# A change to a kernel

A Trainium2 kernel in raw Bass. Each change is traced through the code before it is run; then its result is given, and at the end why.

## The inputs

From the reference program:

~~~python
D_MODEL = 1024
BATCH = 1
SEQ = 512
DEPTH = 1
MIX_WIDTH = D_MODEL
SSM_WIDTH = MIX_WIDTH // 2
SSM_GROUP = 16
SSM_GROUPS = SSM_WIDTH // SSM_GROUP
SSM_STATE = 64
ATTN_WIDTH = MIX_WIDTH - SSM_WIDTH
HEAD_DIM = 64
N_Q_HEADS = ATTN_WIDTH // HEAD_DIM
N_KV_HEADS = 2
Q_PER_KV = N_Q_HEADS // N_KV_HEADS
KV_WIDTH = N_KV_HEADS * HEAD_DIM
IN_WIDTH = SSM_WIDTH + ATTN_WIDTH + 2 * KV_WIDTH
WINDOW = 128
BLOCK = 128
ROPE_DIM = HEAD_DIM // 4
ROPE_THETA = 500000.0
D_FF = -(-8 * D_MODEL // (3 * 256)) * 256
NORM_EPS = 1e-6
DT_MIN = 1e-3
DT_MAX = 1e-1
MASK_VALUE = -1e30
DEPTH_2 = 2
N_MIXERS = 2
N_ATTN_LAYERS = (DEPTH_2 + 1) // 2
N_HGRN_LAYERS = DEPTH_2 // 2
ATTN_HEAD_DIM = 64
ATTN_HEADS = D_MODEL // ATTN_HEAD_DIM
DILATED_PATTERNS = ((128, 1), (512, 4), (2048, 16))
N_GROUPS = len(DILATED_PATTERNS)
ROPE_THETA_2 = 10000.0
HGRN_EXPAND = 128
HGRN_HEADS = D_MODEL // HGRN_EXPAND
HGRN_DK = HGRN_EXPAND
HGRN_DV = D_MODEL // HGRN_HEADS
HGRN_CHUNK = 64
def setup_inputs(seed=0):
    out = dict(first_inputs(seed))
    for name, value in second_inputs(seed + 1).items():
        if name != "x":
            out[name + "_2"] = value
    return out
def setup_inputs(seed=0):
    import zlib
    import numpy as np
    out = dict(_drawn_inputs(seed))
    spreads = {}
    factors = {'ssm_lambda_re': 200.0,
     'b_glu': 5.164,
     'attn_sinks': 7.005,
     'hgrn_norm_g_2': 67.866,
     'lb_logits_2': 8.0,
     'ssm_lambda_im': 35.104,
     'ssm_log_dt': 40.856,
     'ssm_b_re': 48.376,
     'ssm_b_im': 48.768,
     'ssm_c_re': 48.768,
     'ssm_c_im': 48.928}
    for name, (base, spread) in spreads.items():
        noise = np.random.default_rng([zlib.crc32(name.encode()), seed]).standard_normal(out[name].shape)
        drawn = base * np.exp(spread * noise) if base else spread * noise
        out[name] = __import__('jax').numpy.asarray(drawn.astype(out[name].dtype))
    for name, factor in factors.items():
        out[name] = (out[name] * factor).astype(out[name].dtype)
    return out
~~~

## The kernel

This version passes the check below. Parts that the changes do not touch are left out, as marked.

~~~python
from contextlib import ExitStack
import numpy as np
import concourse.bass as bass
from concourse import mybir
P = 128
T = 512
D = 1024
DC = D // P
TB = T // P
HALF = 512
N_PAIR = 16
GW = 32
# ... lines 13 to 25 left out
TWO_PI = 2.0 * np.pi
PI_HI = 6.28125
PI_LO = TWO_PI - PI_HI
PI_IN = 3.1415925
ROUND = 1.5 * 2.0 ** 23
LN2_HI = 0.693359375
LN2_LO = float(np.log(2.0) - 0.693359375)
# ... lines 33 to 38 left out
        self.before = before
# ... lines 40 to 44 left out
def plan():
    rows = [("w_in", 5, 8, [2] * 5), ("w_glu", 2, 4, [4, 4]), ("w_out", 4, 8, [2, 2])]
# ... lines 47 to 54 left out
    stages, slab, tile, s, free = {}, 0, 0, None, {"act": 0, "dve": 0}
    for name, slabs, kc, body in rows:
        s = Stage(name, slab, tile, slabs, kc, body, s, free)
        stages[name] = s
        slab, tile = slab + s.slabs, tile + s.tiles
        free[s.reader] += s.tiles
    return stages
STAGES = plan()
# ... lines 63 to 66 left out
N_GAIN = sum(GAIN_COLS)
def build(nc, w, x_in, gains_in, lam_in, sink_in, b_in, c_in, pos_in, iota_in, const_in, freq_in, mask_in, rope2_in,
# ... lines 69 to 73 left out
    KB = 1024
# ... lines 75 to 81 left out
    BIG_AT = Y_AT + 16 * KB
# ... lines 83 to 106 left out
    b_re = at("b_re", BIG_AT + 56 * KB, [N_PAIR, GW])
    b_im = at("b_im", BIG_AT + 58 * KB, [N_PAIR, GW])
    bb_re = at("bb_re", BIG_AT + 60 * KB, [N_PAIR, GW])
    bb_im = at("bb_im", BIG_AT + 62 * KB, [N_PAIR, GW])
    cos_t = at("cos_t", BIG_AT, [N_PAIR, T])
    sin_t = at("sin_t", BIG_AT + 32 * KB, [N_PAIR, T])
# ... lines 113 to 138 left out
    consts = extra("consts", [4, P])
    ident, swap1, swap2, ones = (consts[:, n, :] for n in range(4))
    ident_b = extra("ident_b", [P], bf16)
    masks = extra("masks", [1536], bf16)
    rope_c = extra("rope_c", [T])
    rope_s = extra("rope_s", [T])
    gains = extra("gains", [N_GAIN])
    lam = extra("lam", [3, N_PAIR])
    par = extra("par", [26, N_PAIR])
    sink = extra("sink", [8])
    eps = extra("eps", [3])
    freq = extra("freq", [1])
# ... lines 151 to 153 left out
    tmp = extra("tmp", [4, T])
    c_re = extra("c_re", [N_PAIR, GW])
    c_im = extra("c_im", [N_PAIR, GW])
    assert used[0] <= nc.sbuf_usable_end, used[0] - nc.sbuf_usable_end
    b_lhs = at("b_lhs", where["sq"], [2, 4, P])
    c_neg = at("c_neg", where["root"], [N_PAIR, GW])
    iota = at("iota", where["tmp"] + 6 * KB, [T])
    pos = at("pos", where["tmp"], [T], i32)
    a_mask = at("a_mask", where["c_re"], [T])
    run_mask = at("run_mask", where["rope_c"], [T])
    stat = at("stat", where["c_im"], [2, 16])
    lbp = at("lbp", where["c_im"] + 256, [6, HG_HEADS])
    start_mask = at("start_mask", where["rope_s"], [T])
# ... lines 167 to 169 left out
    def gain(name, c):
        return gains[:, GAIN_AT[name] + c:GAIN_AT[name] + c + 1]
# ... lines 172 to 183 left out
    XB = counts([("w_in", 8), ("w_glu", 4), ("w_out", 8), ("gate_up", 8), ("attn_in", 8), ("attn_out", 8),
# ... lines 185 to 189 left out
    SUMS = [("pre_mix", 8), ("ssm", 4), ("attn", 4), ("post_mix", 0), ("pre_ffn", 8), ("post_ffn", 0)]
# ... lines 191 to 201 left out
    PR = {name: k for k, name in enumerate(
        ["lr", "dt", "z", "k", "f", "e", "two_k", "em1", "mag", "th", "r", "r_turn", "r_hi", "r_lo", "sin", "sin_half",
         "c1", "am1", "ai", "den", "nr", "ni", "fr", "fi", "t0", "t1"])}
    def sem(name):
        return nc.alloc_semaphore(name)
# ... lines 207 to 209 left out
    tile_done = sem("tile_done")
    tile_free = {e: sem("tile_free_" + e) for e in ("dve", "act")}
    xhi_ready = sem("xhi_ready")
    xlo_ready = sem("xlo_ready")
    y_ready = sem("y_ready")
    merge_ready = sem("merge_ready")
    gate_scaled = sem("gate_scaled")
    silu_ready = sem("silu_ready")
    hid_pre = sem("hid_pre")
    hid_half = sem("hid_half")
    hid_ready = sem("hid_ready")
    sq_ready = sem("sq_ready")
    sq_used = sem("sq_used")
    acc_ready = sem("acc_ready")
    acc_summed = sem("acc_summed")
    root_ready = sem("root_ready")
# ... lines 226 to 231 stand in the diff
    dt_ready = sem("dt_ready")
    turn_ready = sem("turn_ready")
    sines_ready = sem("sines_ready")
    rope_ang = sem("rope_ang")
    rope_ready = sem("rope_ready")
    bb_ready = sem("bb_ready")
    bt_done = sem("bt_done")
    blhs_ready = sem("blhs_ready")
    ang_ready = {e: sem("ang_ready_" + e) for e in ("dve", "pool")}
    ang_used = sem("ang_used")
    bu_done = sem("bu_done")
    bu_free = sem("bu_free")
    scan_ready = sem("scan_ready")
    prod_ready = sem("prod_ready")
    yssm_done = sem("yssm_done")
    pre_gelu = sem("pre_gelu")
# ... lines 248 to 257 left out
    o1t_done = sem("o1t_done")
    h_back = sem("h_back")
    swap_done = sem("swap_done")
    rot_ready = sem("rot_ready")
    vtok_ready = sem("vtok_ready")
    s2_done, max2_ready, p2_ready = sem("s2_done"), sem("max2_ready"), sem("p2_ready")
    p2t_done = sem("p2t_done")
    p2t_dve, p2t_act = sem("p2t_dve"), sem("p2t_act")
    o2_done, o2_ready = sem("o2_done"), sem("o2_ready")
    o2t_done = sem("o2t_done")
    rope2_ready = sem("rope2_ready")
    hm_ready = sem("hm_ready")
    lb_half, lb_exp = sem("lb_half"), sem("lb_exp")
    dec_ready = sem("dec_ready")
    a_done, a_ready = sem("a_done"), sem("a_ready")
    ht_done, ht_ready = sem("ht_done"), sem("ht_ready")
    kv_done, st_ready = sem("kv_done"), sem("st_ready")
# ... lines 275 to 282 stand in the diff
    ROUNDS = [-(-(n1 + 2 * n2) // 4) for _, _, n1, n2 in STEPS2]
    TURNS = np.cumsum([0] + ROUNDS).tolist()
    DVE_TURNS = np.cumsum([0] + [(r + 1) // 2 for r in ROUNDS]).tolist()
    ACT_TURNS = np.cumsum([0] + [r // 2 for r in ROUNDS]).tolist()
    def run(eng, st, body):
        if st.trips == 1:
            body(0, False)
        elif st is LAST:
            with eng.Fori(0, st.trips - 1) as i:
                body(i, False)
            body(st.trips - 1, True)
        else:
            with eng.Fori(0, st.trips) as i:
                body(i, False)
    with nc.Block() as block:
        @block.sync
        def _(sp):
# ... lines 300 to 312 left out
                        sp.dma_start(raw[:, slot, 0:width], part).then_inc(raw_ready[slot], 16)
                with_loop = st.trips > 1
                if with_loop:
                    with sp.Fori(0, st.trips) as i:
                        load(i, False)
                else:
                    load(0, False)
            for c in range(DC):
                sp.wait_ge(result_ready, c + 1)
                sp.dma_start(out[:, c, :], h[:, c, :]).then_inc(out_done, 16)
            sp.wait_ge(out_done, 16 * DC)
        @block.gpsimd
        def _(pool):
            def angle_step(out, src, *how):
                pool.tensor_scalar(out, src, *how)
                pool.drain()
# ... lines 329 to 349 stand in the diff
                    if pr:
                        pool.wait_ge(yssm_done, 4 * pr + n - 3)
                    pool.tensor_tensor(prod[:, n, :], scan[:, part, :], by[:, pr, :], ALU.mult).then_inc(prod_ready, 1)
            for name, event in ACCS:
                plain = name.startswith("mean")
                for c in range(DC):
                    pool.wait_ge(y_ready, YB[event] + c + 1)
                    if plain and c == 1:
                        last = pool.tensor_tensor(acc, y[:, 0, :], y[:, 1, :], ALU.add)
                    elif plain and c:
                        last = pool.tensor_tensor(acc, acc, y[:, c, :], ALU.add)
                    elif not plain:
                        last = pool.tensor_tensor(acc_sq if c else acc, y[:, c, :], y[:, c, :], ALU.mult)
                        if c:
                            pool.drain()
                            last = pool.tensor_tensor(acc, acc, acc_sq, ALU.add)
# ... lines 366 to 369 left out
        def _(pe):
            def slab(st, c, i, xs=None):
                slot, per = (st.slab0 + c) % 2, st.cum[-1]
                pe.wait_ge(wlo_ready, st.slab0 + c + 1 + len(st.body) * i)
                hi, lo = xs or (x_hi, x_lo)
                for m in range(st.body[c]):
                    t0 = st.tile0 + st.cum[c] + m
                    if st.free0 + st.cum[c] + m >= 2:
                        pe.wait_ge(tile_free[st.reader], st.free0 + st.cum[c] + m - 1 + per * i)
                    o = ps[:, t0 % 2, :]
                    for k in range(st.kc):
                        a = (m * st.kc + k) * P
                        pe.matmul(o, w_lo[:, slot, a:a + P], hi[:, k, :], start=k == 0, stop=False)
                        pe.matmul(o, w_hi[:, slot, a:a + P], lo[:, k, :], start=False, stop=False)
                        last = pe.matmul(o, w_hi[:, slot, a:a + P], hi[:, k, :], start=False, stop=k == st.kc - 1)
                    last.then_inc(tile_done, 1)
# ... lines 386 to 388 left out
            def first_slab(st, xs, ready, before, beside):
                slot = st.slab0 % 2
                pe.wait_ge(wlo_ready, st.slab0 + 1)
                hi, lo = xs or (x_hi, x_lo)
                for k in range(st.kc):
                    pe.wait_ge(ready, before + k + 1)
                    for m in range(st.body[0]):
                        if k == 0 and st.free0 + m >= 2:
                            pe.wait_ge(tile_free[st.reader], st.free0 + m - 1)
                        o, a = ps[:, (st.tile0 + m) % 2, :], (m * st.kc + k) * P
                        pe.matmul(o, w_lo[:, slot, a:a + P], hi[:, k, :], start=k == 0, stop=False)
                        pe.matmul(o, w_hi[:, slot, a:a + P], lo[:, k, :], start=False, stop=False)
                        last = pe.matmul(o, w_hi[:, slot, a:a + P], hi[:, k, :], start=False, stop=k == st.kc - 1)
                        if k == st.kc - 1:
                            last.then_inc(tile_done, 1)
                    if beside:
                        beside(k)
            def dense(name, operand=None, xs=None, hid=None, beside=None):
# ... lines 407 to 409 left out
                if st.body[0] > 2:
                    pe.wait_ge(xlo_ready, XB[operand] + st.kc)
                    run(pe, st, lambda i, last: [slab(st, c, i, xs) for c in range(len(st.body))])
                    return
                if operand or hid is not None:
                    first_slab(st, xs, hid_ready if hid is not None else xlo_ready,
                               hid if hid is not None else XB[operand], beside)
                else:
                    slab(st, 0, 0, xs)
                for c in range(1, len(st.body)):
                    slab(st, c, 0, xs)
                with pe.Fori(1, st.trips) as i:
                    for c in range(len(st.body)):
                        slab(st, c, i, xs)
            def feature_sum(name, n):
                for c in range(n):
                    sum_chunk(name, n, c)
            def sum_chunk(name, n, c):
                if SK[name] and c == 0:
                    pe.wait_ge(root_ready, SK[name])
                j = SB[name] + c
                pe.wait_ge(sq_ready, j + 1)
                pe.matmul(ps[:, SUM, :], ones, sq[:, j % 2, :], start=c == 0, stop=c == n - 1).then_inc(sq_used, 1)
            def acc_sum(name):
                pe.wait_ge(root_ready, SK[name])
# ... lines 435 to 444 stand in the diff
                    last = pe.transpose(ps[:, 2 + n, i * P:(i + 1) * P],
                                        bb[:, 4 * i:4 * i + 4, :].rearrange("p a c -> p (a c)"), ident)
            last.then_inc(bt_done, 1)
            for c in range(1, 5):
                slab(st, c, 0)
            def ssm_in(pr):
                i, q = divmod(pr, 4)
                if pr >= 2:
                    pe.wait_ge(bu_free, pr - 1)
                for n in range(2):
                    last = pe.matmul(ps[:, 2 + 2 * (pr % 2) + n, :], b_lhs[GW * q:GW * q + GW, n, i, :],
                                     u[GW * q:GW * q + GW, i, :], start=True, stop=True)
                last.then_inc(bu_done, 1)
            def ssm_out(pr):
                i, q = divmod(pr, 4)
                if q == 0 and i:
# ... lines 461 to 466 left out
            pe.wait_ge(tile_free["dve"], STAGES["w_in"].tiles)
            ssm_in(0)
            ssm_in(1)
            for pr in range(N_PAIR):
                if pr + 2 < N_PAIR:
# ... lines 472 to 526 left out
            feature_sum("ssm", 4)
            feature_sum("attn", 4)
            dense("w_out", "w_out")
            acc_sum("post_mix")
            for n in range(2):
                if n == 0:
                    dense("gate_up0", "gate_up", beside=lambda k: sum_chunk("pre_ffn", DC, k))
# ... lines 534 to 607 left out
            def project_tile(p, sub, i, j):
# ... lines 609 to 616 left out
                for k in range(DC):
                    if isinstance(p, int) and p == 0 and j == 0:
                        pe.wait_ge(xlo_ready, XB["attn_in"] + k + 1)
# ... lines 620 to 632 left out
            for c in range(DC):
                if c >= 2:
                    pe.wait_ge(xlo_ready, XB["attn_out"] + c - 1)
# ... lines 636 to 638 left out
            def norm_and_ffn(layer, proj, up, down, part):
                dense(proj, proj)
                acc_sum(f"mean_mix_{layer}")
                feature_sum(f"var_mix_{layer}", DC)
# ... lines 643 to 646 left out
                feature_sum(f"var_ffn_{layer}", DC)
# ... lines 648 to 650 left out
            def hgrn_tile(hd, par, j, chunks):
                c, m = 2 * par + j // 2, j % 2
                slot, o = (st.slab0 + c) % 2, ps[:, (st.tile0 + 3 * par + j) % 2, :]
# ... lines 654 to 657 left out
                for k in chunks:
                    if isinstance(hd, int) and hd == 0 and j == 0:
                        pe.wait_ge(xlo_ready, XB["hgrn_in"] + k + 1)
# ... lines 661 to 666 left out
            def step(hd, par, project, attend):
                a, old = hd - 1, 1 - par
                if project:
                    hgrn_tile(hd, par, 0, range(DC))
# ... lines 671 to 682 left out
                if project:
                    hgrn_tile(hd, par, 1, range(DC))
# ... lines 685 to 699 left out
                if project:
                    hgrn_tile(hd, par, 2, range(DC - 1 if attend else DC))
                if attend:
# ... lines 703 to 705 left out
                        last = pe.matmul(ps[:, O_BANK, sl], state[:, c, :], q_dec[:, old, sl], start=False, stop=c == 7,
                                         skip_group_check=True)
                    last.then_inc(oh_done, 1)
                    if project:
                        hgrn_tile(hd, par, 2, (DC - 1,))
                    pe.wait_ge(sq_ready, SB["head0"] + a + 1)
                    pe.matmul(ps[:, 5, :], ones, sq[:, 0, :], start=True, stop=True).then_inc(sq_used, 1)
            pe.wait_ge(hm_ready, 48)
            read_out(st.before, st)
            step(0, 0, True, False)
            step(1, 1, True, True)
            with pe.Fori(1, HG_HEADS // 2) as i:
                step(2 * i, 0, True, True)
                step(2 * i + 1, 1, True, True)
            step(HG_HEADS, 0, False, True)
            pe.wait_ge(oh_ready, HG_HEADS)
# ... lines 722 to 731 stand in the diff
            def split_hi(st, c, i, unready=False):
                n0 = st.slab0 + c + 1
                slot, trip = n0 % 2, len(st.body)
                act.wait_ge(raw_ready[slot], 16 * (n0 // 2 + 1 + (trip // 2) * i))
                if n0 >= 2:
                    act.wait_ge(tile_done, st.tile0 + st.cum[c] + st.cum[-1] * i)
                act.activation(w_hi[:, slot, :], raw[:, slot, :], ACT.Copy).then_inc(whi_ready, 1)
            def part_hi(event, c, src, scale=1.0):
                act.activation(chunk(x_hi, c), src, ACT.Copy, scale=scale).then_inc(xhi_ready, 1)
            def square(name, c, src):
                j = SB[name] + c
                if j >= 2:
                    act.wait_ge(sq_used, j - 1)
                act.activation(sq[:, j % 2, :], src, ACT.Square).then_inc(sq_ready, 1)
            def take_root(name, n, width, e=0):
                if name in ACC:
                    act.wait_ge(acc_summed, ACC[name] + 1)
                else:
                    act.wait_ge(sq_used, SB[name] + n)
                act.wait_ge(eps_ready, 1)
                if SK[name]:
# ... lines 753 to 759 stand in the diff
                part_hi("w_in", c, x_raw[:, c, :], gain("g_pre_mix", c))
            act.wait_ge(raw_ready[0], 16)
            act.activation(w_hi[:, 0, :], raw[:, 0, :], ACT.Copy).then_inc(whi_ready, 1)
            w_in = STAGES["w_in"]
            split_hi(w_in, 0, 0)
            for c in range(DC):
                square("pre_mix", c, x_raw[:, c, :])
            take_root("pre_mix", DC, D)
            act.activation(masks[:, :], mask_raw[:, :], ACT.Copy)
            act.activation(ident_b[:, :], ident, ACT.Copy).then_inc(mask_ready, 1)
# ... lines 770 to 782 stand in the diff
            for c in range(1, 5):
                split_hi(w_in, c, 0)
                for pr in range(max(0, 4 * c - 4), 4 * c):
                    if pr in POOL_PAIRS:
# ... lines 787 to 793 stand in the diff
                    act.wait_ge(xlo_ready, XB["w_glu"] + i - 1)
                act.activation(tmp[:, 2 + i % 2, :], tmp[:, i % 2, :], ACT.Gelu_apprx_tanh)
                act.drain()
                part_hi("w_glu", i, tmp[:, 2 + i % 2, :])
            act.wait_ge(vt1_done, 1)
            act.activation(v1_tok[:, :, :].rearrange("p a c -> p (a c)"), ps[:, 2, :], ACT.Copy).then_inc(vt1_ready, 1)
            with act.Fori(0, 2) as i:
                for s in range(8):
                    hh, (b, n) = s // 4, BLOCKS1[s % 4]
                    act.wait_ge(max1_ready, 8 * i + s + 1)
                    if s >= 2:
                        act.wait_ge(p1t_ready, 8 * i + s - 1)
                    st_ = stat[:, s % 2, :]
                    for m in range(2):
                        act.activation(p1[:, s % 2, 2 * P * m:2 * P * m + n * P], ps[:, 3 + s % 2, 2 * P * m:2 * P * m + n * P],
                                       ACT.Exp, bias=st_[:, 4 + m:5 + m], scale=0.125, accum_out=st_[:, 8 + m:9 + m])
                    act.activation(st_[:, 6:8], st_[:, 6:8], ACT.Exp).then_inc(p1_ready, 1)
# ... lines 811 to 847 left out
            for n in range(2):
                def gated(st, c, i, n=n):
# ... lines 850 to 853 left out
                    if n == 0:
                        act.wait_ge(prod_ready, 4 * N_PAIR)
# ... lines 856 to 864 left out
            act.dma_start(rope_c[:, :], rope2_in[:, 0]).then_inc(rope2_ready, 16)
            act.dma_start(rope_s[:, :], rope2_in[:, 1]).then_inc(rope2_ready, 16)
            st = STAGES["attn_in"]
            def attention(p, sub, i, project, attend):
                pa = p - 1
                for j in range(10):
# ... lines 871 to 878 left out
                    if attend and j <= 7:
# ... lines 880 to 882 left out
                        act.activation(p2[:, j % 2, 0:n1 * P], ps[:, 2, 0:n1 * P], ACT.Exp, bias=st_[:, 2:3],
                                       scale=0.125, accum_out=st_[:, 4:5])
                        act.activation(p2[:, j % 2, n1 * P:(n1 + 2 * n2) * P].rearrange("p (a c) -> p a c", a=2),
                                       ps[:, 3:5, 0:n2 * P], ACT.Exp, bias=st_[:, 2:3],
                                       scale=0.125, accum_out=st_[:, 5:6]).then_inc(p2_ready, 1)
# ... lines 888 to 921 left out
            def layer_norm(layer, part):
                act.wait_ge(acc_summed, ACC[f"mean_{part}_{layer}"] + 1)
                act.activation(root[:, :], ps[:, SUM, :], ACT.Copy, scale=1.0 / D).then_inc(root_ready, 1)
# ... lines 925 to 928 left out
            def normed(layer, part, n, after):
                for c in range(DC):
                    act.wait_ge(y_ready, YB[f"res_{part}_{layer}"] + c + 1)
                    g, b = gain(f"ln_{part}_g{n}", c), gain(f"ln_{part}_b{n}", c)
                    last = act.activation(h[:, c, :], y[:, c, :], ACT.Identity, scale=g, bias=b)
                    if after:
                        act.activation(x_hi[:, c, :], y[:, c, :], ACT.Identity, scale=g, bias=b).then_inc(xhi_ready, 1)
# ... lines 936 to 953 left out
            def split_next(hd, par, i, n):
                c = 2 * par + n + 1
# ... lines 956 to 959 left out
            def step(hd, par, i, project, attend):
                a = hd - 1
                banks = [ps[:, (st.tile0 + 3 * par + j) % 2, :] for j in range(3)]
                if project:
                    split_next(hd, par, i, 0)
# ... lines 965 to 967 left out
                    act.activation(hg_q[:, par, :], banks[0], ACT.Silu).then_inc(tile_free["act"], 1)
# ... lines 969 to 973 left out
                if project:
                    act.wait_ge(tile_done, st.tile0 + 3 * hd + 2)
                    act.activation(hg_s[:, par, :], banks[1], ACT.Sigmoid)
                    act.activation(hg_k[:, par, :], banks[1], ACT.Sigmoid, scale=-1.0).then_inc(tile_free["act"], 1)
                    split_next(hd, par, i, 1)
# ... lines 979 to 981 left out
                if project:
                    act.wait_ge(tile_done, st.tile0 + 3 * hd + 3)
                    act.activation(hg_v[:, par, :], banks[2], ACT.Copy).then_inc(tile_free["act"], 1)
                if attend:
                    act.wait_ge(sq_used, SB["head0"] + a + 1)
                    act.wait_ge(rstd_ready, SK_ROOT["head0"] + a)
                    act.activation(root[:, :], ps[:, 5, :], ACT.Sqrt, bias=eps[:, 0:1], scale=1.0 / P) \
# ... lines 989 to 1005 left out
        def _(dve):
            tt, ts, stt, settle = dve.tensor_tensor, dve.tensor_scalar, dve.scalar_tensor_tensor, dve.drain
            def split_lo(st, c, i):
                n0 = st.slab0 + c + 1
                slot = n0 % 2
                dve.wait_ge(whi_ready, n0 + 1 + len(st.body) * i)
                tt(w_lo[:, slot, :], raw[:, slot, :], w_hi[:, slot, :].bitcast(f32), ALU.subtract).then_inc(wlo_ready, 1)
            def part_lo(event, c, src):
                dve.wait_ge(xhi_ready, XB[event] + c + 1)
                tt(chunk(x_lo, c), src, chunk(x_hi, c).bitcast(f32), ALU.subtract).then_inc(xlo_ready, 1)
            def part_lo_gain(event, c, src, scale):
                dve.wait_ge(xhi_ready, XB[event] + c + 1)
                stt(x_lo[:, c, :], src, scale, x_hi[:, c, :].bitcast(f32), ALU.mult, ALU.subtract).then_inc(xlo_ready, 1)
            def invert(name):
                dve.wait_ge(root_ready, SK[name] + 1)
                dve.reciprocal(rstd[:, :], root[:, :]).then_inc(rstd_ready, 1)
                settle()
# ... lines 1023 to 1034 stand in the diff
                ts(col("z"), z, -87.0, 88.0, ALU.max, ALU.min)
                settle()
                ts(col("k"), col("z"), float(1 / np.log(2.0)), ROUND, ALU.mult, ALU.add)
                settle()
                ts(col("k"), col("k"), ROUND, None, ALU.subtract)
                settle()
                stt(col("f"), col("k"), -LN2_HI, col("z"), ALU.mult, ALU.add)
                settle()
                stt(col("f"), col("k"), -LN2_LO, col("f"), ALU.mult, ALU.add)
                ts(col("two_k").bitcast(i32), col("k"), 127.0, 2.0 ** 23, ALU.add, ALU.mult)
                settle()
                ts(col("e"), col("f"), 1 / 5040.0, None, ALU.mult)
                for factor in (720.0, 120.0, 24.0, 6.0, 2.0, 1.0):
                    settle()
                    stt(col("e"), col("e"), 1 / factor, col("f"), ALU.add, ALU.mult)
                settle()
            def reduce_turns(angle, k, by):
                stt(angle, k, -PI_HI, angle, ALU.mult, ALU.add)
                settle()
                stt(angle, k, -PI_LO, angle, ALU.mult, ALU.add)
                settle()
            li = lam[:, 1, :]
            ts(col("lr"), lam[:, 0, :], -1e-4, None, ALU.min)
            exp_parts(lam[:, 2, :])
            stt(col("dt"), col("e"), 1.0, col("two_k"), ALU.add, ALU.mult)
            settle()
            tt(col("t0"), col("lr"), col("dt"), ALU.mult)
            tt(col("th"), li, col("dt"), ALU.mult)
            settle()
            exp_parts(col("t0"))
            tt(col("t0"), col("two_k"), col("e"), ALU.mult)
            settle()
            stt(col("em1"), col("two_k"), -1.0, col("t0"), ALU.add, ALU.add)
            ts(col("k"), col("th"), float(1 / TWO_PI), ROUND, ALU.mult, ALU.add)
            settle()
            ts(col("mag"), col("em1"), 1.0, None, ALU.add)
            ts(col("k"), col("k"), ROUND, None, ALU.subtract)
            dve.tensor_copy(col("r"), col("th"))
            settle()
            reduce_turns(col("r"), col("k"), 0)
# ... lines 1075 to 1085 stand in the diff
            settle()
            stt(col("c1"), col("c1"), -2.0, col("mag"), ALU.mult, ALU.mult)
            settle()
            tt(col("am1"), col("c1"), col("em1"), ALU.add)
            tt(col("den"), col("lr"), col("lr"), ALU.mult)
            tt(col("t0"), li, li, ALU.mult)
            settle()
            tt(col("den"), col("den"), col("t0"), ALU.add)
            tt(col("nr"), col("am1"), col("lr"), ALU.mult)
            tt(col("t1"), col("ai"), li, ALU.mult)
            settle()
            dve.reciprocal(col("den"), col("den"))
            tt(col("nr"), col("nr"), col("t1"), ALU.add)
            tt(col("ni"), col("ai"), col("lr"), ALU.mult)
            tt(col("t0"), col("am1"), li, ALU.mult)
            settle()
            tt(col("ni"), col("ni"), col("t0"), ALU.subtract)
# ... lines 1103 to 1106 left out
            fr = col("fr").unsqueeze(2).to_broadcast([P, N_PAIR, GW])
            fi = col("fi").unsqueeze(2).to_broadcast([P, N_PAIR, GW])
            scratch = tmp[:, 0, :].rearrange("p (a c) -> p a c", a=N_PAIR)
            for dst, first, second, op in ((bb_re, b_re, b_im, ALU.subtract), (bb_im, b_im, b_re, ALU.add)):
                tt(dst[:, :, :], fr, first[:, :, :], ALU.mult)
                tt(tmp[:, 2, :].rearrange("p (a c) -> p a c", a=N_PAIR), fi, second[:, :, :], ALU.mult)
                settle()
                last = tt(dst[:, :, :], dst[:, :, :], tmp[:, 2, :].rearrange("p (a c) -> p a c", a=N_PAIR), op)
# ... lines 1115 to 1118 left out
            ts(tmp[:, 1, :], tmp[:, 1, :], freq[:, 0:1], None, ALU.mult)
            settle()
            ts(tmp[:, 0, :], tmp[:, 1, :], float(1 / TWO_PI), ROUND, ALU.mult, ALU.add)
            settle()
            ts(tmp[:, 0, :], tmp[:, 0, :], ROUND, None, ALU.subtract)
            settle()
            reduce_turns(tmp[:, 1, :], tmp[:, 0, :], 0)
            ts(tmp[:, 1, :], tmp[:, 1, :], PI_IN, -PI_IN, ALU.min, ALU.max).then_inc(rope_ang, 1)
            invert("pre_mix")
            st = STAGES["w_in"]
            places = [u[:, c, :] for c in range(4)] + [q1[:, c, :] for c in range(4)] + [k1[:, :], v1[:, :]]
            dve.wait_ge(mask_ready, 1)
            dve.wait_ge(sq_used, DC)
            for c in range(5):
                if c:
                    split_lo(st, c, 0)
                for m in range(2):
                    t = 2 * c + m
                    dve.wait_ge(tile_done, t + 1)
# ... lines 1138 to 1154 stand in the diff
            for pr in range(N_PAIR):
                i, q = divmod(pr, 4)
                dve.wait_ge(ang_used, pr + 1)
                dve.wait_ge(bu_done, pr + 1)
                re, im = ps[:, 2 + 2 * (pr % 2), :], ps[:, 3 + 2 * (pr % 2), :]
                settle()
                tt(mod[:, 0, :], re, cos_t[:, pr, :], ALU.mult)
                tt(mod[:, 1, :], im, sin_t[:, pr, :], ALU.mult)
                tt(mod[:, 2, :], im, cos_t[:, pr, :], ALU.mult)
                tt(mod[:, 3, :], re, sin_t[:, pr, :], ALU.mult).then_inc(bu_free, 1)
                settle()
                tt(mod[:, 0, :], mod[:, 0, :], mod[:, 1, :], ALU.add)
                tt(mod[:, 2, :], mod[:, 2, :], mod[:, 3, :], ALU.subtract)
                settle()
                mag = par[:, PR["mag"], pr:pr + 1].to_broadcast([P, T])
                if pr:
# ... lines 1171 to 1175 left out
                if (q == 0 and i) or pr == N_PAIR - 1:
                    done = [i - 1] if q == 0 else [i]
                    for c in done:
                        dve.wait_ge(yssm_done, 16 * c + 16)
                        if c >= 2:
                            dve.wait_ge(xlo_ready, XB["w_glu"] + c - 1)
                        stt(tmp[:, c % 2, :], u[:, c, :], gain("d", c), ps[:, 6, :], ALU.mult, ALU.add).then_inc(pre_gelu, 1)
                        part_lo("w_glu", c, tmp[:, 2 + c % 2, :])
            dve.wait_ge(kr1_swap, 1)
            tt(tmp[:, 0, :], ps[:, 3, :], rope_s[:, :], ALU.mult)
            tt(k1[:, :], k1[:, :], rope_c[:, :], ALU.mult)
            settle()
            tt(k1[:, :], k1[:, :], tmp[:, 0, :], ALU.add).then_inc(kr1_ready, 1)
            with dve.Fori(0, 2) as i:
                for m in range(2):
                    dve.wait_ge(qr1_swap, 2 * i + m + 1)
                    tt(tmp[:, m, :], ps[:, (2, SUM)[m], :], rope_s[:, :], ALU.mult)
                    tt(qr1[:, m, :], chunk(q1, 2 * i + m), rope_c[:, :], ALU.mult)
                    settle()
                    tt(qr1[:, m, :], qr1[:, m, :], tmp[:, m, :], ALU.add).then_inc(qr1_ready, 1)
                def maximum1(s):
                    hh, (b, n) = s // 4, BLOCKS1[s % 4]
                    st_ = stat[:, s % 2, :]
                    sinks = sink[:, ds(4 * i + 2 * hh, 2)]
# ... lines 1200 to 1203 left out
                    stt(st_[:, 2:4], st_[:, 0:2], 0.125, sinks, ALU.mult, ALU.max)
                    settle()
                    ts(st_[:, 4:6], st_[:, 2:4], -1.0, None, ALU.mult)
                    tt(st_[:, 6:8], sinks, st_[:, 2:4], ALU.subtract).then_inc(max1_ready, 1)
                maximum1(0)
                for s in range(8):
# ... lines 1210 to 1220 left out
                    for m in range(2):
                        last = ts(o1_tok[:, b, ds(256 * i + 128 * m + 64 * hh, 64)], ps[:, 6, 64 * m:64 * m + 64],
# ... lines 1223 to 1228 left out
            for c in range(2):
                split_lo(st, c, 0)
                for m in range(2):
                    j = 2 * c + m
                    dve.wait_ge(gate_ready, j + 1)
                    stt(y[:, j, :], ps[:, (st.tile0 + 2 * j) % 2, :], gain("b_glu", j), tmp[:, j % 2, :],
# ... lines 1235 to 1238 left out
            for c in range(DC):
                if c == 4:
                    invert("attn")
                stt(y[:, c, :], y[:, c, :], gain("g_ssm", c) if c < 4 else gain("g_attn", c - 4), rstd[:, :],
# ... lines 1243 to 1260 left out
            def keep(t, bank):
                ts(chunk(y, t), bank, 1.0, None, ALU.mult).then_inc(tile_free["dve"], 1)
            def keep_and_tell(t, bank):
                ts(chunk(y, t), bank, 1.0, None, ALU.mult).then_inc(tile_free["dve"], 1)
# ... lines 1265 to 1270 left out
            def residual(t, bank):
                stt(chunk(y, t), chunk(h, t), ALPHA, bank, ALU.mult, ALU.add).then_inc(tile_free["dve"], 1)
# ... lines 1273 to 1276 left out
            def post_norm(name, g, after, event):
                invert(name)
                for c in range(DC):
                    stt(y[:, c, :], y[:, c, :], gain(g, c), rstd[:, :], ALU.mult, ALU.mult)
# ... lines 1281 to 1291 left out
            for n in range(2):
                def gated(st, c, i, n=n):
# ... lines 1294 to 1306 left out
                    tt(chunk(hid_lo, k), tmp[:, 3, :], chunk(hid_hi, k).bitcast(f32), ALU.subtract).then_inc(hid_ready, 1)
# ... lines 1308 to 1312 left out
            def attention(p, sub, i, project, attend):
                pa = p - 1
                for j in range(10):
# ... lines 1316 to 1324 left out
                    if attend and j <= 7:
# ... lines 1326 to 1331 left out
                        ts(st_[:, 2:3], st_[:, 0:1], st_[:, 1:2], -0.125, ALU.max, ALU.mult).then_inc(max2_ready, 1)
                    if attend and 1 <= j <= 8:
# ... lines 1334 to 1342 left out
                        ts(place, ps[:, 7, 0:64], st_[:, 7:8], None, ALU.mult).then_inc(o2_ready, 1)
                    if project and j <= 8 and j % 2 == 0:
# ... lines 1345 to 1347 left out
                        tt(w_lo[:, n0 % 2, :], raw[:, n0 % 2, :], w_hi[:, n0 % 2, :].bitcast(f32), ALU.subtract) \
                            .then_inc(wlo_ready, 1)
                    if project and j >= 1 and (j - 1) % 3 != 2:
                        dve.wait_ge(swap_done, 9 * p + j)
                        tile = qkv[:, sub, j - 1, :]
                        tt(tmp[:, 0, :], ps[:, 7, :], rope_s[:, :], ALU.mult)
                        tt(tile, tile, rope_c[:, :], ALU.mult)
# ... lines 1355 to 1365 left out
            def hidden(key):
                def body(st, c, i):
                    for m in range(2):
# ... lines 1369 to 1373 left out
                        tt(chunk(hid_lo, k), tmp[:, 2 + t % 2, :], chunk(hid_hi, k).bitcast(f32), ALU.subtract) \
                            .then_inc(hid_ready, 1)
                return body
            def layer_norm(layer, part, n, after):
                dve.wait_ge(root_ready, SK[f"mean_{part}_{layer}"] + 1)
                for c in range(DC):
                    tt(y[:, c, :], y[:, c, :], root[:, :], ALU.subtract).then_inc(y_ready, 1)
# ... lines 1381 to 1398 left out
            l0, l1 = gains[:, a0:a0 + HG_HEADS], gains[:, b0:b0 + HG_HEADS]
            tt(lbp[:, 4, :], l0, l1, ALU.max)
            settle()
            tt(lbp[:, 2, :], l0, lbp[:, 4, :], ALU.subtract)
            tt(lbp[:, 3, :], l1, lbp[:, 4, :], ALU.subtract).then_inc(lb_half, 1)
# ... lines 1404 to 1413 left out
            def split_next(hd, par, n):
                slot, width = (st.slab0 + 2 * par + n + 1) % 2, SLAB // 2 if n == 0 else SLAB
                dve.wait_ge(whi_ready, st.slab0 + 2 * hd + n + 2)
                tt(w_lo[:, slot, 0:width], raw[:, slot, 0:width], w_hi[:, slot, 0:width].bitcast(f32), ALU.subtract) \
                    .then_inc(wlo_ready, 1)
            def step(hd, par, project, attend):
                a, old = hd - 1, 1 - par
                if project:
                    split_next(hd, par, 0)
                if attend:
# ... lines 1424 to 1426 left out
                    for c in range(7):
# ... lines 1428 to 1432 left out
                        last = ts(state[:, c + 1, :], state[:, c + 1, :] if c else kv, decay, None, ALU.mult)
# ... lines 1434 to 1436 left out
                if project:
                    split_next(hd, par, 1)
                    lb, rest_ = lbp[:, 0, ds(hd, 1)], lbp[:, 1, ds(hd, 1)]
                    dve.wait_ge(tile_free["act"], st.free0 + 3 * hd + 2)
                    ts(tmp[:, 0, :], hg_s[:, par, :], rest_, lb, ALU.mult, ALU.add)
# ... lines 1442 to 1445 left out
                    dve.tensor_tensor_scan(f_cum[:, par, :], f_run[:, :], f_start[:, :], 0.0, ALU.mult, ALU.add)
                    settle()
                    dve.reciprocal(f_run[:, :], f_cum[:, par, :])
                    tt(q_dec[:, par, :], hg_q[:, par, :], f_cum[:, par, :], ALU.mult)
                    settle()
                    stt(k_dec[:, par, :], hg_k[:, par, :], rest_, f_run[:, :], ALU.mult, ALU.mult).then_inc(dec_ready, 1)
                if attend:
# ... lines 1453 to 1455 left out
                    stt(chunk(hg_o, a), ps[:, SUM, :], gains[:, ds(GAIN_AT["g_hgrn"] + a, 1)], rstd[:, :], ALU.mult,
# ... lines 1457 to 1486 left out
def shape_constants():
# ... lines 1488 to 1498 left out
    freq = np.where(d < 16, inv1[d % 8], 0.0).astype(np.float32)[:, None]
    inv2 = (np.float32(10000.0) ** (-np.arange(32, dtype=np.float32) * np.float32(2.0 / 64))).astype(np.float32)
    angle = (t[None, :] * inv2[np.arange(P) % 32][:, None]).astype(np.float32)
    rope2 = np.stack([np.cos(angle), np.sin(angle)], 1).astype(np.float32)
# ... lines 1503 to 1506 left out
    return {
        "iota_in": np.ascontiguousarray(np.broadcast_to(t, (P, T))), "const_in": const, "freq_in": freq,
        "mask_in": np.ascontiguousarray(np.concatenate(parts, 1)), "rope2_in": rope2, "hmask_in": hmask,
    }
def layout(a):
    sent = {}
    w_in = a["w_in"][0]
    heads = w_in[:, HALF:2 * HALF].reshape(D, 2, 4, 64).transpose(0, 2, 1, 3).reshape(D, HALF)
    w_in = np.concatenate([w_in[:, :HALF], heads, w_in[:, 2 * HALF:]], 1)
# ... lines 1516 to 1519 left out
    w = {"w_in": slabs(w_in, 8, np.arange(10), 2),
# ... lines 1521 to 1547 left out
    sent["gains_in"] = np.concatenate([columns(v) for v in vectors], 1)
    def by_state(v):
        return v.reshape(N_PAIR, P).T
    log_dt = np.broadcast_to(a["ssm_log_dt"][0][:, None], (32, 64))
    sent["lam_in"] = np.stack([by_state(a["ssm_lambda_re"][0]), by_state(a["ssm_lambda_im"][0]), by_state(log_dt)], 1)
    sinks = a["attn_sinks"][0].reshape(2, 2, 2).transpose(1, 0, 2)
    sent["sink_in"] = np.broadcast_to(sinks.reshape(1, 8), (P, 8))
    def padded(v):
        o = np.zeros((N_PAIR, 2, 64, 2, 16), np.float32)
        v = v.reshape(N_PAIR, 2, 64, 16)
        for g in range(2):
            o[:, g, :, g, :] = v[:, g]
        return o.reshape(N_PAIR, P, GW).transpose(1, 0, 2)
# ... lines 1561 to 1576 left out
~~~

## The check

Each version is built for the chip and then run in the instruction-level simulator with its race detector on. The run must end, and the outputs must be finite and agree with the reference within bounds. A version can fail by a data race, a semaphore race, a deadlock, NaN or inf, wrong values, a read of memory that it has not written, or a refusal by the build. The simulator fills memory that was never written with NaN and refuses most reads of bytes that still belong to an earlier tile.

## Change 1, to the kernel above

~~~diff
--- before.py
+++ after.py
@@ -226,6 +226,7 @@
     result_ready = sem("result_ready")
     rstd_ready = sem("rstd_ready")
     x_ready = [sem("x_ready0"), sem("x_ready1")]
+    gains_ready = sem("gains_ready")
     small_ready = sem("small_ready")
     eps_ready = sem("eps_ready")
     mask_ready = sem("mask_ready")
@@ -275,8 +276,8 @@
     oh_done, oh_ready = sem("oh_done"), sem("oh_ready")
     out_done = sem("out_done")
     LAST = STAGES["down_h1"]
-    SMALL = 12
-    POOL_PAIRS = range(3, N_PAIR, 4)
+    SMALL = 11
+    POOL_PAIRS = range(3, N_PAIR, 3)
     BLOCKS1 = [(b, min(b, 1) + 1) for b in range(TB)]
     BLOCKS2 = [(b, min(b, 1) + 1, b + 1) for b in range(TB)]
     STEPS2 = [(hh, *blk) for hh in range(2) for blk in BLOCKS2]
@@ -329,21 +330,19 @@
             pool.wait_ge(small_ready, 16 * SMALL)
             pool.wait_ge(turn_ready, 2)
             for pr in POOL_PAIRS:
-                if pr == 15:
+                if pr == 12:
                     pool.wait_ge(bt_done, 1)
                 ang, k = sin_t[:, pr, :], cos_t[:, pr, :]
                 r_hi, r_lo, r_turn = (par[:, PR[n], pr:pr + 1] for n in ("r_hi", "r_lo", "r_turn"))
                 pool.tensor_scalar(ang, iota[:, :], r_hi, None, ALU.mult)
                 angle_step(k, iota[:, :], r_turn, ROUND, ALU.mult, ALU.add)
-                angle_step(k, k, ROUND, -PI_HI, ALU.subtract, ALU.mult)
-                pool.tensor_tensor(ang, ang, k, ALU.add)
-                angle_step(k, k, PI_LO / PI_HI, None, ALU.mult)
-                pool.tensor_tensor(ang, ang, k, ALU.add)
+                angle_step(k, k, ROUND, None, ALU.subtract)
+                pool.tensor_tensor(ang, ang, k, ALU.subtract)
                 pool.drain()
                 angle_step(k, iota[:, :], r_lo, None, ALU.mult)
                 pool.tensor_tensor(ang, ang, k, ALU.add)
                 pool.drain()
-                pool.tensor_scalar(ang, ang, PI_IN, -PI_IN, ALU.min, ALU.max).then_inc(ang_ready["pool"], 1)
+                pool.tensor_scalar(ang, ang, 0.5, -0.5, ALU.min, ALU.max).then_inc(ang_ready["pool"], 1)
             for pr in range(N_PAIR):
                 for n, (part, by) in enumerate(((0, cos_t), (0, sin_t), (1, sin_t), (1, cos_t))):
                     pool.wait_ge(scan_ready, 2 * pr + part + 1)
@@ -435,10 +434,8 @@
                 pe.wait_ge(acc_ready, ACC[name] + 1)
                 pe.matmul(ps[:, SUM, :], ones, acc, start=True, stop=True).then_inc(acc_summed, 1)
             pe.wait_ge(small_ready, 16 * SMALL)
-            pe.wait_ge(xlo_ready, XB["w_in"] + DC)
             st = STAGES["w_in"]
-            slab(st, 0, 0)
-            feature_sum("pre_mix", DC)
+            first_slab(st, None, xlo_ready, XB["w_in"], lambda k: sum_chunk("pre_mix", DC, k))
             pe.wait_ge(bb_ready, 1)
             for n, bb in enumerate((bb_re, bb_im)):
                 for i in range(4):
@@ -722,10 +719,11 @@
             norm_and_ffn("h", "hgrn_out", "up_h", "down_h", FFN2_PART)
         @block.scalar
         def _(act):
-            small = [(gains, gains_in), (consts, const_in), (lam, lam_in), (sink, sink_in), (freq, freq_in),
+            small = [(consts, const_in), (lam, lam_in), (sink, sink_in), (freq, freq_in),
                      (pos, pos_in), (iota, iota_in), (b_re, b_in[:, 0]), (b_im, b_in[:, 1]),
                      (c_re, c_in[:, 0]), (c_im, c_in[:, 1]), (mask_raw, mask_in)]
             assert len(small) == SMALL
+            act.dma_start(gains[:, :], gains_in).then_inc(gains_ready, 16)
             for dst, src in small:
                 dst = dst[:, :, :] if len(dst.shape) == 3 else dst[:, :]
                 act.dma_start(dst, src).then_inc(small_ready, 16)
@@ -753,7 +751,7 @@
                     act.wait_ge(rstd_ready, SK_ROOT[name])
                 act.activation(root[:, :], ps[:, SUM, :], ACT.Sqrt, bias=eps[:, e:e + 1], scale=1.0 / width) \
                    .then_inc(root_ready, 1)
-            act.wait_ge(small_ready, 16 * SMALL)
+            act.wait_ge(gains_ready, 16)
             for c in range(DC):
                 if c % 4 == 0:
                     act.wait_ge(x_ready[c // 4], 16)
@@ -770,13 +768,13 @@
             act.wait_ge(turn_ready, 1)
             act.activation(par[:, PR["sin"], :], par[:, PR["r"], :], ACT.Sin)
             act.activation(par[:, PR["sin_half"], :], par[:, PR["r"], :], ACT.Sin, scale=0.5).then_inc(sines_ready, 1)
-            def sin_cos(co, si, angle):
-                act.activation(co, angle, ACT.Abs)
-                act.activation(si, angle, ACT.Sin)
+            def sin_cos(co, si, angle, unit):
+                act.activation(co, angle, ACT.Abs, scale=unit)
+                act.activation(si, angle, ACT.Sin, scale=unit)
                 act.drain()
                 return act.activation(co, co, ACT.Sin, scale=-1.0, bias=eps[:, 2:3])
             act.wait_ge(rope_ang, 1)
-            sin_cos(rope_c[:, :], rope_s[:, :], tmp[:, 1, :]).then_inc(rope_ready, 1)
+            sin_cos(rope_c[:, :], rope_s[:, :], tmp[:, 1, :], 1.0).then_inc(rope_ready, 1)
             act.wait_ge(bt_done, 1)
             act.activation(b_lhs[:, 0, :, :].rearrange("p a c -> p (a c)"), ps[:, 2, :], ACT.Copy)
             act.activation(b_lhs[:, 1, :, :].rearrange("p a c -> p (a c)"), ps[:, 3, :], ACT.Copy).then_inc(blhs_ready, 1)
@@ -787,7 +785,7 @@
                         act.wait_ge(ang_ready["pool"], POOL_PAIRS.index(pr) + 1)
                     else:
                         act.wait_ge(ang_ready["dve"], pr - sum(other < pr for other in POOL_PAIRS) + 1)
-                    sin_cos(cos_t[:, pr, :], sin_t[:, pr, :], sin_t[:, pr, :]).then_inc(ang_used, 1)
+                    sin_cos(cos_t[:, pr, :], sin_t[:, pr, :], sin_t[:, pr, :], 2 * PI_IN).then_inc(ang_used, 1)
             for i in range(4):
                 act.wait_ge(pre_gelu, i + 1)
                 if i >= 2:
@@ -1023,12 +1021,13 @@
             for n, value in enumerate((RMS_EPS, LN_EPS, np.pi / 2)):
                 last = dve.memset(eps[:, n:n + 1], float(value))
             last.then_inc(eps_ready, 1)
-            dve.wait_ge(small_ready, 16 * SMALL)
+            dve.wait_ge(gains_ready, 16)
             for c in range(DC):
                 part_lo_gain("w_in", c, x_raw[:, c, :], gain("g_pre_mix", c))
             dve.wait_ge(whi_ready, 1)
             tt(w_lo[:, 0, :], raw[:, 0, :], w_hi[:, 0, :].bitcast(f32), ALU.subtract).then_inc(wlo_ready, 1)
             split_lo(STAGES["w_in"], 0, 0)
+            dve.wait_ge(small_ready, 16 * SMALL)
             def col(name):
                 return par[:, PR[name], :]
             def exp_parts(z):
@@ -1075,11 +1074,14 @@
             ts(col("r"), col("r"), PI_IN, -PI_IN, ALU.min, ALU.max)
             settle()
             ts(col("r_turn"), col("r"), float(1 / TWO_PI), None, ALU.mult).then_inc(turn_ready, 1)
-            ts(col("t1"), col("r"), 2048.0, ROUND, ALU.mult, ALU.add)
-            settle()
-            ts(col("r_hi"), col("t1"), ROUND, 1 / 2048.0, ALU.subtract, ALU.mult)
-            settle()
-            tt(col("r_lo"), col("r"), col("r_hi"), ALU.subtract).then_inc(turn_ready, 1)
+            settle()
+            ts(col("t1"), col("r_turn"), 65536.0, ROUND, ALU.mult, ALU.add)
+            dve.tensor_copy(col("r_lo"), col("r"))
+            settle()
+            ts(col("r_hi"), col("t1"), ROUND, 1 / 65536.0, ALU.subtract, ALU.mult)
+            settle()
+            reduce_turns(col("r_lo"), col("r_hi"), 0)
+            ts(col("r_lo"), col("r_lo"), float(1 / TWO_PI), None, ALU.mult).then_inc(turn_ready, 1)
             dve.wait_ge(sines_ready, 1)
             tt(col("c1"), col("sin_half"), col("sin_half"), ALU.mult)
             tt(col("ai"), col("mag"), col("sin"), ALU.mult)
@@ -1138,17 +1140,16 @@
                     tt(places[t], ps[:, t % 2, :], rstd[:, :], ALU.mult).then_inc(tile_free["dve"], 1)
                 for pr in [pr for pr in range(max(0, 4 * c - 4), 4 * c) if pr not in POOL_PAIRS]:
                     ang, k = sin_t[:, pr, :], cos_t[:, pr, :]
-                    if pr == 12:
+                    if pr == 13:
                         dve.wait_ge(bt_done, 1)
                     ts(ang, iota[:, :], par[:, PR["r_hi"], pr:pr + 1], None, ALU.mult)
                     ts(k, iota[:, :], par[:, PR["r_turn"], pr:pr + 1], ROUND, ALU.mult, ALU.add)
                     settle()
-                    ts(k, k, ROUND, None, ALU.subtract)
-                    settle()
-                    reduce_turns(ang, k, 0)
-                    stt(ang, iota[:, :], par[:, PR["r_lo"], pr:pr + 1], ang, ALU.mult, ALU.add)
-                    settle()
-                    ts(ang, ang, PI_IN, -PI_IN, ALU.min, ALU.max).then_inc(ang_ready["dve"], 1)
+                    stt(k, k, ROUND, ang, ALU.subtract, ALU.subtract)
+                    settle()
+                    stt(ang, iota[:, :], par[:, PR["r_lo"], pr:pr + 1], k, ALU.mult, ALU.subtract)
+                    settle()
+                    ts(ang, ang, 0.5, -0.5, ALU.min, ALU.max).then_inc(ang_ready["dve"], 1)
             ts(c_neg[:, :, :], c_re[:, :, :], -1.0, None, ALU.mult)
             ts(c_im[:, :, :], c_im[:, :, :], -1.0, None, ALU.mult)
             settle()
~~~

### Trace

1. The diff in order.
 - New semaphore `gains_ready`; `SMALL` 12 to 11; `POOL_PAIRS` step 4 to 3.
 - Pool: `bt_done` wait moves to pair 12; angle arithmetic on `sin_t`, `cos_t` rows now in turns.
 - PE: `slab` plus `feature_sum` becomes `first_slab` with `sum_chunk` beside, on banks 0, 1 and `SUM`.
 - ACT: the gains DMA gets its own semaphore; the `small_ready` wait becomes `gains_ready`; `sin_cos` gains `unit`.
 - DVE: waits on gains first, on small later; new `r_hi`, `r_lo`; `bt_done` wait at pair 13; shorter angle chain.

2. Counts. The list now holds consts, lam, sink, freq, pos, iota, b_re, b_im, c_re, c_im, mask_raw: 11, so the assert holds and 16*11 = 176 is the full count. `gains_ready` receives one increment of 16 and the waits ask 16. The Trainium skill's DMA page says only the full count means that all the data has landed; both waits ask the full count.

3. Does ACT now read small inputs too early? `part_hi` reads only `x_raw` and gains, covered by `x_ready` and `gains_ready`. The squares read `x_raw`. `take_root("pre_mix")` waits `sq_used` for 8 and `eps_ready`. Then `masks` reads `mask_raw` and `ident_b` reads `ident`, with no `small_ready` wait of ACT's own. PE executes `pe.wait_ge(small_ready, 16 * SMALL)` before its first `sum_chunk`, and `sq_used` = 8 comes only from those matmuls. The chain DMA, PE, `sq_used`, ACT orders both reads.

4. DVE before its moved wait: `part_lo_gain` (gains, `x_raw`, `x_hi`) and two `w_lo` splits, none of them a small input. `lam` is first read after `dve.wait_ge(small_ready, 16 * SMALL)`. Could the early writes to `x_hi`, `x_lo`, `w_hi`, `w_lo` land on destinations of small DMAs still in flight? Each small input is consumed later than those writes in the old program too, so bytes shared with them would already have lost their data. `sq` is overlaid by `b_lhs`, which is not a DMA destination. `root` is written after `sq_used` 8, hence after small.

5. PE `first_slab`: `st.slab0` = 0, `body[0]` = 2, `kc` = 8, `tile0` = `free0` = 0. It waits `wlo_ready` 1, then at k = 0 `xlo_ready` 1, at k = 4 five, at k = 7 eight. `x_hi[k]` is ordered through DVE's `xhi_ready` wait. With `free0` + m at 0 and 1, no `tile_free` wait arises. Groups: m = 0 in bank 0, m = 1 in bank 1, the sum in `SUM`; each has one start at k = 0. The PSUM page of the skill forbids two open groups that both start only in one bank and quadrant; here there are three banks. `tile_done` rises at k = 7, twice, as before. Slabs 1 to 4 follow with all of `x_lo` waited.

6. Is there a cycle with the interleaving? At k = 2 PE waits `sq_ready` 3; ACT's third square needs `sq_used` 1, given at k = 0. At k = 7 ACT needs `sq_used` 6, given at k = 5. ACT reaches the squares after `part_hi` x8, `w_hi` and `split_hi(w_in, 0, 0)`, whose n0 = 1 skips its `tile_done` wait. DVE's `wlo_ready` 1 needs only `whi_ready` 1. No loop closes.

7. Pairs. `range(3, 16, 3)` is 3, 6, 9, 12, 15. `sin_t` starts at 32 KB and has 2 KB rows, so `b_re` (56 KB) is row 12, `b_im` row 13, `bb_re` row 14, `bb_im` row 15. Pool's first row in that range is 12, with its wait there and 15 after it. DVE keeps 13 and 14; its first is 13, with its wait there. `bt_done` follows `bb_ready` and the transposes, so all four buffers are spent.

8. ACT's counts: pair 3 waits pool 1, pair 6 pool 2, pair 12 pool 4, pair 15 pool 5. For pair 13 the DVE count is 13 - 5 + ... the sum over others below 13 is 4 (3, 6, 9, 12), giving 13 - 4 + 1 = 10; DVE's pairs 0,1,2,4,5,7,8,10,11,13 make it the tenth. Pair 14 asks 11. Pool's wait on `bt_done` cannot hang, since ACT passes its own `bt_done` wait first and PE needs nothing from Pool there.

9. Pool now writes rows 6, 9 and 12 instead of 7 and 11, without DVE's `mask_ready` and `sq_used` waits. Does `mask_raw` or `x_raw` lie on `cos_t` or `sin_t` rows 6, 9 or 12? Their addresses are in the left-out lines. An `x_raw` of 16 KB spans eight rows and could not have avoided the old 3, 7, 11 inside the region; a 6 KB `mask_raw` could. The printed lines do not settle that, so it stays a residual risk and no finding.

10. Values of `r_hi`, `r_lo`. `t1` = `r_turn` * 65536 + ROUND stays within 32768 of ROUND, so it rounds to an integer. `r_hi` is a multiple of 2^-16 up to 0.5. `r_lo` starts as a copy of `r` in radians, then `reduce_turns` subtracts `r_hi` * 6.28125 (201/32, 8 bits times 15: exact) and `r_hi` * PI_LO, then scales to turns. iota up to 511 times 15 bits fits in 24 bits, exact. Settles stand between t1 and `r_hi`, between `r_hi` and the reduction, and `reduce_turns` ends with one. `turn_ready` reaches 2 at the last write.

11. The angle chains. DVE: k = (k - ROUND) - ang = K - ang, then iota * r_lo - k = ang - K + iota * r_lo: the sign is right. Pool: ang - K, drain, k = iota * r_lo, drain, add, drain. The first `ang` write is followed by two `angle_step` drains before its read. Both clip to 0.5 turn.

12. ACT: scale 2 * PI_IN gives at most 3.1415925, the old bound. Abs with the positive scale gives |angle| in radians; cosine is Sin(pi/2 - that), within half pi. The loss is near 1.5e-7 rad. Rope passes unit 1.0 on an angle still in radians, so both callers agree. Abs still reads `si` before Sin overwrites it, and the drain precedes the read of `co`.

13. Weighing: no printed line yields a fault. The riskiest new access is ACT's read of `mask_raw` and `ident` without its own small wait, closed by `pe.wait_ge(small_ready, 16 * SMALL)` before the `sq_used` increments. The unseen address of `mask_raw` against Pool's new rows leaves some doubt of a data race. The forecast is a pass.

Verdict before the run: it passes the check (chance of passing: 84 in 100).

### Result

The version passed the check.

## Why change 1 passed

A near version failed with a data race:

~~~text
RaceCondition: Single-core race (core 0)
READ(par_102) without proper synchronization with prior op WRITE(par_102) which is DVE instruction #53, but this READ is only synchronized with DVE instructions through #52.
Prior Instruction I-9907 : DVE TensorScalarPtr out=[dt.float32@par_102_set+176:[[416, 128], [1, 16]]] in=[dt.float32@par_102_set+160:[[416, 128], [1, 16]], 0.15915494309189535] op0=AluOpType.mult reverse0=False op1=AluOpType.bypass reverse1=False apply_transpose=False is_tensor_scalar_addr=False is_scalar_tensor_tensor=False is_tensor_tensor_scan=False negate_second_output=False  update:S[turn_ready]++1
[cut]
~~~

From that version to this one:

~~~diff
--- before.py
+++ after.py
@@ -1075,4 +1075,5 @@
             settle()
             ts(col("r_turn"), col("r"), float(1 / TWO_PI), None, ALU.mult).then_inc(turn_ready, 1)
+            settle()
             ts(col("t1"), col("r_turn"), 65536.0, ROUND, ALU.mult, ALU.add)
             dve.tensor_copy(col("r_lo"), col("r"))
~~~

The riskiest place is the new derivation of `r_hi`. The old code computed `col("t1")` from `col("r")`, which a `settle()` already covered. So `col("r_turn")` could be written directly before it. The new line `ts(col("t1"), col("r_turn"), 65536.0, ROUND, ALU.mult, ALU.add)` reads what the preceding DVE instruction has just written. The added `settle()` (`dve.drain`) between them keeps it ordered.

The near version differs only by lacking that line. Its message names a write at `par_102_set+176`. With 16 columns per name, 176/16 = 11 is `r_turn`. The source, 160/16 = 10, is `r`, and the write updates `turn_ready`. The read is synchronized only through DVE #52, while the write is #53. The message does not print the reader. It is likely the `t1` line, the next DVE instruction.

The deciding rule comes from the message and the skill's VectorE page: issue order does not make a same-engine read-after-write safe, and the flush after each op does not either. The increment on `turn_ready` does not order DVE's `t1` read, since before that read DVE waits neither on it nor on anything behind it. That page measured stale tails on trn2, so the near version could likely go wrong on a chip (not run). Later reads of `t1`, `r_hi` and `r_lo` each have a settle before them.

The trace in hindsight. No step names the pair that decided the near version. Step 10 comes closest: "Settles stand between t1 and `r_hi`, between `r_hi` and the reduction" is true, but it omits the settle between the `r_turn` write and the `t1` read.

Step 6 is false at "DVE's `wlo_ready` 1 needs only `whi_ready` 1". The `tt` also follows `dve.wait_ge(gains_ready, 16)` and eight `part_lo_gain` calls, each waiting on `xhi_ready`. ACT issues those increments before the squares, so still no cycle closes.

Step 9 rested on left-out addresses. The pass settles, for the checker, that `mask_raw` does not race with Pool's new rows. The counts in steps 2, 7 and 8 recompute correctly (11 inputs, rows 12 to 15, tenth DVE pair).

To carry over. When a change makes a DVE instruction take its input from a different column or buffer, find that input's last DVE writer and check that a drain or a wait stands between them; a `then_inc` on the writer does not order the same engine's next read.
